# A change to a kernel

A Trainium2 kernel in raw Bass. Each change is traced through the code before it is run; then its result is given, and at the end why.

## The inputs

From the reference program:

~~~python
D_MODEL = 1024
BATCH = 1
SEQ = 256
DEPTH = 2
N_A_LAYERS = DEPTH // 2
N_B_LAYERS = DEPTH - N_A_LAYERS
PLE_DIM = 256
D_FF = 2816
EPS = 1e-6
N_SUBNORMS = 8
MLSTM_HEADS = 4
MLSTM_DV = D_MODEL // MLSTM_HEADS
MLSTM_DK = MLSTM_DV // 2
MLSTM_CHUNK = 128
MLSTM_QK_W = MLSTM_HEADS * MLSTM_DK
MLSTM_IN = 2 * MLSTM_QK_W + 2 * D_MODEL + 2 * MLSTM_HEADS
DIFF_HEAD_DIM = 64
DIFF_HEADS = D_MODEL // (2 * DIFF_HEAD_DIM)
Q_BLOCK = 128
DEPTH_2 = 1
D_CONV = D_MODEL
CONV_WIDTH = 3
N_HEADS = 16
HEAD_DIM = 64
D_ATTN = N_HEADS * HEAD_DIM
ATTN_PATTERNS = ((128, 1), (512, 4), (2048, 16))
QB = 128
IN_COLS = 4 * D_CONV + 4 * D_ATTN + 2 * D_MODEL
_drawn_inputs = setup_inputs
def setup_inputs(seed=0):
    out = dict(first_inputs(seed))
    for name, value in second_inputs(seed + 1).items():
        if name != "x":
            out[name + "_2"] = value
    return out
def setup_inputs(seed=0):
    import zlib
    import numpy as np
    out = dict(_drawn_inputs(seed))
    spreads = {}
    factors = {'norm_g_2': 8.0, 'b_merge_2': 42.401, 'final_g_2': 7.35, 'w_out_attn_2': 3.569}
    for name, (base, spread) in spreads.items():
        noise = np.random.default_rng([zlib.crc32(name.encode()), seed]).standard_normal(out[name].shape)
        drawn = base * np.exp(spread * noise) if base else spread * noise
        out[name] = jnp.asarray(drawn.astype(out[name].dtype))
    for name, factor in factors.items():
        out[name] = (out[name] * factor).astype(out[name].dtype)
    return out
~~~

## The kernel

This version passes the check below. Parts that the changes do not touch are left out, as marked.

~~~python
import math
from contextlib import ExitStack
import numpy as np
import concourse.bass as bass
from concourse import mybir
F32 = mybir.dt.float32
F32R = mybir.dt.float32r
BF16 = mybir.dt.bfloat16
I32 = mybir.dt.int32
ALU = mybir.AluOpType
ACT = mybir.ActivationFunctionType
AX = mybir.AxisListType.X
P = 128
TILES = 2
# ... lines 15 to 32 left out
MH, MDK, MDV = 4, 128, 256
DH = 8
LAM0 = 0.8 - 0.6 * math.exp(-0.3)
AH, AD = 16, 64
# ... lines 37 to 40 left out
S = {}
_at = 0
for _k, _v in _N.items():
    S[_k] = _at
# ... lines 45 to 89 left out
def program(nc, A, out):
    ctx = ExitStack()
    with ctx:
        def sb(name, shape, dt=F32):
            return ctx.enter_context(nc.sbuf_tensor(name, shape, dt))
        def sem(name):
            return ctx.enter_context(nc.semaphore(name))
# ... lines 97 to 107 left out
        ident = sb("ident", [P, P])
# ... lines 109 to 126 left out
        def area(at, *shape):
            n = int(np.prod(shape))
            assert at + n <= ARENA, (at, shape)
            v = arena[:, at:at + n]
            if len(shape) == 2:
                v = v.rearrange("p (a b) -> p a b", a=shape[0])
            if len(shape) == 3:
                v = v.rearrange("p (a b c) -> p a b c", a=shape[0], b=shape[1])
            return v
# ... lines 136 to 148 left out
        k_bounce = nc.dram_tensor("k_bounce", (4, P, 512), F32, kind="Internal").ap()
# ... lines 150 to 160 left out
        m_qn = area(2048, TILES, 512)
        m_kn = area(3072, TILES, 512)
        m_qT = area(4096, MH, 256)
        m_kT = area(5120, MH, 256)
# ... lines 165 to 168 left out
        m_PT = (area(3584, 512), area(13312, 512))
        m_C = area(2048, D)
        m_ksc = area(1280, 512)
        at = 1024
        m_g = area(at, TILES, 8)
# ... lines 174 to 179 stand in the diff
        h_qT = area(4096, 8, 256)
        h_o = area(4096, 8, TILES, P)
        h_s = area(6144, 2, TILES, 512)
        h_uT = area(8192, 2, 256, 4)
        h_zT = area(10240, 8, 256)
# ... lines 185 to 188 left out
        h_bounce = [nc.dram_tensor(f"h_bounce{w}", (6, P, P), F32, kind="Internal").ap()
# ... lines 190 to 203 left out
        h_blocks = {c: area(at, 1024) for c, at in ((0, 8192), (1, 9216), (2, 10240), (3, 11264), (7, 11264),
                                                      (9, 11264), (11, 11264), (13, 8192))}
        h_unit_bounce = {c: nc.dram_tensor(f"h_unit{c}", (8 if c < 4 else 2, P, P if c < 4 else 4 * P), F32, kind="Internal").ap() for c in H_UNITS}
# ... lines 207 to 213 left out
        acc = ctx.enter_context(nc.psum_tensor("acc", [P, TILES, D], F32))
        gu = ctx.enter_context(nc.psum_tensor("gu", [P, TILES, 512], F32))
        tb = ctx.enter_context(nc.psum_tensor("tb", [P, 2, 512], F32))
# ... lines 217 to 276 left out
        def tok(t):
            return slice(t * P, (t + 1) * P)
# ... lines 279 to 309 left out
        m_copied = sem("m_copied")
# ... lines 311 to 315 left out
        m_diag_ready = sem("m_diag_ready")
        m_spread = sem("m_spread")
        m_am_ready = sem("m_am_ready")
        m_last_rhs = sem("m_last_rhs")
        m_last_in_psum = sem("m_last_in_psum")
# ... lines 321 to 328 stand in the diff
        m_inter_in_psum = sem("m_inter_in_psum")
        m_qn_den_ready = sem("m_qn_den_ready")
        m_scores_in_psum = sem("m_scores_in_psum")
        m_p_ready = sem("m_p_ready")
        m_pt_in_psum = sem("m_pt_in_psum")
# ... lines 334 to 338 left out
        m_spread_used = sem("m_spread_used")
# ... lines 340 to 380 left out
        def _(sp):
            def small_loads():
                sp.dma_start(rows2[0:8], A["kv_norm"].rearrange("(k c) -> k c", c=P)).then_inc(rows2_landed, 16)
                sp.dma_start(rows2[8:16], A["norm_g_2"][0].rearrange("(k c) -> k c", c=P)
                             ).then_inc(rows2_landed, 16)
                sp.dma_start(rows2[16:40], A["conv_w_2"][0].rearrange("w (k c) -> (w k) c", c=P)
                             ).then_inc(rows2_landed, 16)
                sp.dma_start(p_nat, A["p"][0, 0].rearrange("(t p) c -> p t c", p=P)).then_inc(p_landed, 16)
                sp.dma_start(bg_bc[:], A["mlstm_b_gates"].broadcast_to([P, 8])).then_inc(wg_landed, 16)
                sp.dma_start(wg_raw[:], A["mlstm_w_in"][0].rearrange("(k p) c -> p k c", p=P)[:, :, 3072:3080]
                             ).then_inc(wg_landed, 16)
            def load(slot, halves):
                if slot.turn is None and slot.s == 1:
                    sp.wait_ge(x_landed[0], 16)
                    sp.dma_start(x[:, 1, :], A["x"][0, tok(1), :]).then_inc(x_landed[1], 16)
                if slot.turn is None and slot.s == 2:
                    sp.wait_ge(raw_landed[0], 32)
                if slot.turn is None and slot.s == NRAW:
                    small_loads()
                if slot.turn is None and slot.s == NRAW + 1:
                    sp.dma_start(gain_bc, A["norm_g"][0, 1].rearrange("(o d) -> o d", o=1).broadcast_to([P, D])
                                 ).then_inc(gain_landed, 16)
                if slot.turn is not None or slot.s >= NRAW:
                    sp.wait_ge(lo_ready, slot.count(-NRAW))
                for view, src in halves:
                    sp.dma_start(view, src).then_inc(raw_landed[slot.raw], 16)
            def store_keys():
                sp.wait_ge(k_blocks_turned, 2)
                for i in range(4):
                    sp.dma_start(k_bounce[i].rearrange("(j b) n -> b j n", j=4), k_blocks[32 * i:32 * i + 32]
                                 ).then_inc(k_bounced, 16)
            def load_keys():
                sp.wait_ge(k_bounced, 64)
                to = kT.rearrange("p k (t n) -> p (k t) n", t=TILES)
                for i in range(4):
                    sp.dma_start(to[:, :, 32 * i:32 * i + 32], k_bounce[i].rearrange("c (n a) -> c n a", a=32)
                                 ).then_inc(kt_landed, 16)
            def ffn(name, w_in, w_out, amid=None):
                up_src = w_in.rearrange("(k p) c -> p k c", p=P)
                down_src = w_out.rearrange("(f p) c -> p f c", p=P)
                def up(n, slot, half):
                    dst = w_raw[:, slot.raw, :].rearrange("p (k u c) -> p k u c", k=4, u=2)
                    load(slot, [(dst[:, :, u, :], up_src[:, 4 * half:4 * half + 4, bass.ds(n * CH + u * FF, CH)])
                                for u in range(2)])
                def down(n, slot):
                    dst = w_raw[:, slot.raw, :].rearrange("p (f c) -> p f c", f=2)
                    load(slot, [(dst[:, f:f + 1, :], down_src[:, bass.ds(n * 2 + f, 1), :]) for f in range(2)])
# ... lines 428 to 435 left out
                with sp.Fori(0, (NIT - 3) // 2) as i:
# ... lines 437 to 446 left out
            def store_unit(c):
                sp.wait_ge(h_unit_turned, H_UNIT_NO[c] + 2)
                run = 32 if c < 4 else 4 * 32
                pieces = h_unit_bounce[c].rearrange("n (j b) (i r) -> b (n j) i r", j=4, i=4)
                for i in range(4):
                    sp.dma_start(pieces[:, :, i, :], h_blocks[c][32 * i:32 * i + 32].rearrange("b (n r) -> b n r", r=run)
                                 ).then_inc(h_unit_stored, 16)
            def load_unit(c):
                n = H_UNITS.index(c)
                sp.wait_ge(h_unit_stored, 128 if n < 2 else 64 * (n + 1))
                if n:
                    sp.wait_ge(h_unit_landed, 16 * n)
                if c < 4:
                    to = h_turned[c].rearrange("p k (t a) -> p (k t) a", t=TILES)
                else:
                    to = h_turned[c].rearrange("p (t a) k -> p t (a k)", t=TILES)
                sp.dma_start(to, h_unit_bounce[c].rearrange("n p r -> p n r")).then_inc(h_unit_landed, 16)
            def turns_after(i):
                for c in H_LOAD_UNITS.get(i, ()):
# ... lines 466 to 471 stand in the diff
                if halves_first:
                    order = [(c, j) for j in range(2) for c in cols]
                for i, (col, j) in enumerate(order):
                    slot = At(s0 + i)
                    dst = w_raw[:, slot.raw, :].rearrange("p (k c) -> p k c", k=4)
                    load(slot, [(dst[:, 2 * k:2 * k + 2, :],
                                 src[:, 4 * j + 2 * k:4 * j + 2 * k + 2, col:col + 512]) for k in range(2)])
                    if after:
                        after(i)
            def ple(name, w_proj, w_gate):
                slot = At(S[name])
                dst = w_raw[:, slot.raw, :].rearrange("p (f c) -> p f c", f=2)
                src = w_proj.rearrange("(f p) c -> p f c", p=P)
                load(slot, [(dst[:, f, :], src[:, f, :]) for f in range(2)])
# ... lines 486 to 493 stand in the diff
            ffn("F2", A["w_ffn_in"][1, 0], A["w_ffn_out"][1, 0], amid=store_keys)
            load_keys()
            linear(S["DQ"], A["diff_w_q"][0], both)
            linear(S["DO"], A["diff_w_out"][0], both, halves_first=True)
            ffn("F3", A["w_ffn_in"][1, 1], A["w_ffn_out"][1, 1])
            ple("P1", A["w_ple_proj"][1], A["w_ple_gate"][1])
            linear(S["HI"], A["w_in_2"][0], [512 * c for c in H_ORDER], after=turns_after)
            linear(S["HC"], A["w_out_conv_2"][0], both)
            linear(S["HA"], A["w_out_attn_2"][0], both)
            linear(S["HO"], A["w_o_2"][0], both)
            for t in range(TILES):
                sp.wait_ge(out_ready, t + 1)
                sp.dma_start(out[0, tok(t), 0:512], f_out[:, t, 0:512]).then_inc(out_landed, 16)
                sp.wait_ge(out_half_ready, t + 1)
                sp.dma_start(out[0, tok(t), 512:1024], f_out[:, t, 512:1024]).then_inc(out_landed, 16)
            sp.wait_ge(out_landed, 32 * TILES)
        @block.gpsimd
        def _(pool):
# ... lines 512 to 514 left out
            pool.memset(ident[:], 0.0).then_inc(ident_ready, 1)
            pool.wait_ge(ident_ready, 1)
            pool.affine_select(out=ident[:], in_=ident[:], compare_op=ALU.not_equal, fill=1.0, base=0,
# ... lines 518 to 531 left out
            def subtract(slot):
                pool.wait_ge(hi_ready, slot.count())
                for part in range(SLOT // PART):
                    cols = slice(PART * part, PART * part + PART)
                    ins = pool.tensor_tensor(w_lo[:, slot.spl, cols], w_raw[:, slot.raw, cols],
                                             w_hi[:, slot.spl, cols].bitcast(F32), ALU.subtract)
                ins.then_inc(lo_ready, 1)
            pool.wait_ge(lo_ready, 1)
            subtract(At(1))
            pool.wait_ge(lo_ready, 3)
            for s in range(3, NSPL):
                subtract(At(s))
            pool.wait_ge(wg_split, 1)
            pool.tensor_tensor(wg_lo[:], wg_raw[:], wg_hi[:].bitcast(F32), ALU.subtract).then_inc(wg_split, 1)
            with pool.Fori(0, TOTAL // NSPL - 1) as i:
                for j in range(NSPL):
                    subtract(At(NSPL + j, i))
            for s in range(TOTAL - TOTAL % NSPL, TOTAL):
                subtract(At(s))
        @block.scalar
        def _(act):
            linked = [0]
            def link(ins):
                linked[0] += 1
                ins.then_inc(act_link, 1)
                act.wait_ge(act_link, linked[0])
            def round_hi(slot):
# ... lines 559 to 561 left out
                nc.scalar.copy(w_hi[:, slot.spl, :], w_raw[:, slot.raw, :]).then_inc(hi_ready, 1)
# ... lines 563 to 583 left out
            def t_hi(q, t, halves=(0, 1)):
# ... lines 585 to 588 left out
                for half in halves:
# ... lines 590 to 592 left out
                    if q == "F2":
                        act.wait_ge((tile0_used, slot_used)[t], S["F2"])
                        act.wait_ge(xf_scaled, half + 1)
                        nc.scalar.copy(hi, xF[:, 4 * half:4 * half + 4, tok(t)]).then_inc(t_hi_ready, 1)
                        continue
                    if q in GAIN:
                        act.wait_ge(t_scaled, scaled_units(u))
                        nc.scalar.copy(hi, b).then_inc(t_hi_ready, 1)
# ... lines 601 to 606 left out
                    else:
                        nc.scalar.copy(hi, b).then_inc(t_hi_ready, 1)
# ... lines 609 to 633 left out
            def ffn(name, following):
# ... lines 635 to 638 left out
                def iteration(n, a, has_down):
# ... lines 640 to 658 left out
                    if n < NIT - 1:
                        silu(1)
                        if n == 0 and name == "F0":
# ... lines 662 to 664 left out
                            nc.scalar.copy(wg_hi[:], wg_raw[:]).then_inc(wg_split, 1)
# ... lines 666 to 716 left out
                def by_rows(n, i, a):
# ... lines 718 to 724 left out
                    for j in range(2):
                        act.wait_ge(h_ready, i * 4 + (2 * NIT * f + 2 * n + j + 1))
                        nc.scalar.copy(h_rows(n)[0][:, j, :], up_rows(j)[:, 0:2 * P]).then_inc(row_hi_ready, 1)
# ... lines 728 to 731 left out
            def p_hi(layer):
                act.wait_ge(pt_in_psum, layer + 1)
                nc.scalar.copy(pT_hi, (acc[:, 1, 0:512], tb[:, 1, :])[layer].rearrange("p (k c) -> p k c", k=2)
# ... lines 735 to 760 left out
            def mlstm():
                m, s0 = PRE["MI"], S["MI"]
# ... lines 763 to 766 left out
                nc.scalar.activation(m_l, m_e, ACT.Ln, bias=1.0).then_inc(m_softlog, 1)
                for j in range(4, 8):
                    ahead(At(s0 + j))
                act.wait_ge(m_am_ready, 1)
                for h in range(MH):
                    ins = nc.scalar.activation(m_am[:, 0, tok(h)], m_am[:, 0, tok(h)], ACT.Exp,
# ... lines 773 to 785 stand in the diff
                for h in range(MH):
                    ins = nc.scalar.activation(m_am[:, 1, tok(h)], m_am[:, 1, tok(h)], ACT.Exp,
                                               bias=m_negmx[:, 4 + h:5 + h])
# ... lines 789 to 795 stand in the diff
                nc.scalar.copy(m_C.rearrange("p (a b) -> p a b", a=2), gu[:]).then_inc(m_state_ready, 1)
                def output_gate(c, t):
                    act.wait_ge((tile0_used, slot_used)[t], s0 + 2 * c + 2)
                    nc.scalar.activation(pair(c, t), pair(c, t), ACT.Sigmoid,
                                         scale=rstd[:, 2 * m + t:2 * m + t + 1]).then_inc(m_o_gate, 1)
                def turned_p(t):
                    act.wait_ge(m_pt_in_psum, t + 1)
                    nc.scalar.copy(m_PT[t], tb[:, t, :]).then_inc(m_pt_ready, 1)
                def head_sums(t):
# ... lines 805 to 809 left out
                    for h in range(MH):
# ... lines 811 to 823 left out
                t_hi("MO", 0)
                head_sums(1)
                output_gate(5, 1)
                t_hi("MO", 1)
                load_gain(A["norm_g"][0, 3])
                out_linear("MO", "F1")
            def diff():
# ... lines 831 to 854 left out
                def turned(i):
# ... lines 856 to 858 left out
                    nc.scalar.copy(difT[:, i % 2, :], tb[:, 1, 0:256]).then_inc(d_dt_ready, 1)
# ... lines 860 to 919 left out
            def hybrid():
# ... lines 921 to 923 left out
                def store_heads(m):
                    act.wait_ge(h_blocks_turned, 2 * m + 2)
                    pieces = h_bounce[m % 2].rearrange("n (j b) (i a) -> b (n j) i a", j=4, i=4)
# ... lines 927 to 937 left out
                def step(k):
# ... lines 939 to 943 left out
                    if h < AH:
                        act.wait_ge(h_negmax, h + 1)
                        at = 0
# ... lines 947 to 952 left out
                for c in range(20):
# ... lines 954 to 966 left out
                    if c == 15:
                        act.wait_ge(h_scores, AH)
                        act.dma_start(h_bm[0], A["b_merge_2"][:, 0:D].broadcast_to([P, D])).then_inc(h_bm_landed, 16)
# ... lines 970 to 979 left out
                act.dma_start(h_bm[1], A["b_merge_2"][:, D:2 * D].broadcast_to([P, D])).then_inc(h_bm_landed, 16)
# ... lines 981 to 1021 left out
            act.dma_start(x[:, 0, :], A["x"][0, tok(0), :]).then_inc(x_landed[0], 16)
            act.dma_start(rows1, A["norm_g"].rearrange("l n (k c) -> (l n k) c", c=P)).then_inc(rows1_landed, 16)
# ... lines 1024 to 1053 left out
            act.dma_start(p_nat, A["p"][1, 0].rearrange("(t p) c -> p t c", p=P)).then_inc(p_landed, 16)
            act.dma_start(lamv, A["diff_lambda"][0].rearrange("(o a) d -> o (a d)", o=1).broadcast_to([P, 256])
                          ).then_inc(d_landed, 16)
            act.dma_start(subln, A["diff_subln"].rearrange("o d -> d o")).then_inc(d_landed, 16)
# ... lines 1058 to 1075 left out
        def _(dve):
            linked = [0]
            def link(ins):
                linked[0] += 1
                ins.then_inc(dve_link, 1)
                dve.wait_ge(dve_link, linked[0])
            v = nc.vector
            def rsqrt_steps(sums, mean, z, tmp, inv_n, root=None):
                link(v.tensor_scalar(mean, sums, inv_n, EPS, ALU.mult, ALU.add))
                link(v.tensor_scalar(z.bitcast(I32), mean.bitcast(I32), -0.5, MAGIC, ALU.mult, ALU.add))
                for c in (3.0, 12.0, 768.0):
# ... lines 1087 to 1089 left out
                    else:
                        link(v.tensor_tensor(tmp, z, mean, ALU.mult))
                        link(v.tensor_tensor(tmp, tmp, z, ALU.mult))
                        to = z if root is None or c < 768.0 else root
# ... lines 1094 to 1101 left out
            def t_units(q, t, halves=(0, 1), amid=None):
                def scale(u):
# ... lines 1104 to 1106 left out
                    kc, to = (b.rearrange("p (k c) -> p k c", k=4)
                              for b in (t_bank(q, t, u % 2), scaled_bank(q, t, u % 2)))
                    v.tensor_tensor(to, kc, gain_of(q, u % 2), ALU.mult).then_inc(t_scaled, 1)
                def low(u):
                    half = u % 2
                    dve.wait_ge(t_hi_ready, u + 1)
                    to = (slice(4 * half, 4 * half + 4), tok(t))
# ... lines 1114 to 1122 left out
                    else:
                        v.tensor_tensor(xT_lo[:, to[0], to[1]], b, hi, ALU.subtract).then_inc(t_lo_ready, 1)
# ... lines 1125 to 1138 left out
            def boundary(name, gain_no, weight, last_slot, following, before=None, between=None):
                n = POST[name]
                dve.wait_ge(gain_landed, 16 * gain_no)
                for t in range(TILES):
# ... lines 1143 to 1148 left out
                    for half in range(2):
# ... lines 1150 to 1156 left out
                        v.scalar_tensor_tensor(x[:, t, cols], y, weight * ZS, x[:, t, cols],
                                               ALU.mult, ALU.add).then_inc(x_ready, 1)
# ... lines 1159 to 1173 left out
            def ffn(name, gain_no, following):
# ... lines 1175 to 1202 left out
                def iteration(n):
# ... lines 1204 to 1221 left out
                    if n < NIT - 1:
# ... lines 1223 to 1225 left out
                        v.tensor_tensor(hT_lo, tb[:, 0, :].rearrange("p (k c) -> p k c", k=2),
                                        hT_hi.bitcast(F32), ALU.subtract).then_inc(ht_lo_ready, 1)
                        return
                    def hidden_lo(t):
                        dve.wait_ge(ht_hi_ready, turned_count(f, n, t))
                        v.tensor_tensor((hT_lo, xT_lo)[t][:, 0:2, tok(t)],
                                        tb[:, t, 0:2 * P].rearrange("p (k c) -> p k c", k=2),
                                        (hT_hi, xT_hi)[t][:, 0:2, tok(t)].bitcast(F32), ALU.subtract
# ... lines 1234 to 1237 left out
                def skewed_two():
# ... lines 1239 to 1243 left out
                    def low(n):
                        dve.wait_ge(ht_hi_ready, turned_count(f, n))
                        v.tensor_tensor(hT_lo, tb[:, 0, :].rearrange("p (k c) -> p k c", k=2),
                                        hT_hi.bitcast(F32), ALU.subtract).then_inc(ht_lo_ready, 1)
# ... lines 1248 to 1270 left out
            def p_lo(layer):
                dve.wait_ge(pt_hi_ready, layer + 1)
                v.tensor_tensor(pT_lo, (acc[:, 1, 0:512], tb[:, 1, :])[layer].rearrange("p (k c) -> p k c", k=2),
                                pT_hi.bitcast(F32), ALU.subtract).then_inc(pt_lo_ready, 1)
# ... lines 1275 to 1280 left out
            def mlstm():
                m, s0 = PRE["MI"], S["MI"]
# ... lines 1283 to 1285 left out
                def take(c):
                    for t in range(TILES):
                        dve.wait_ge((tile0_used, slot_used)[t], s0 + 2 * c + 2)
                        dst = (m_qn[:, t, :], m_kn[:, t, :], m_v[:, t, 0:512], m_v[:, t, 512:1024])[c]
                        if c == 1:
                            v.tensor_scalar(dst, pair(c, t), r(t), float(MDK) ** -0.5, ALU.mult, ALU.mult
                                            ).then_inc(m_copied, 1)
                        else:
                            v.tensor_scalar(dst, pair(c, t), r(t), None, ALU.mult).then_inc(m_copied, 1)
# ... lines 1295 to 1298 left out
                for t in range(TILES):
                    ins = v.scalar_tensor_tensor(m_g[:, t, :], tb[:, 1, 8 * t:8 * t + 8], r(t), bg_bc[:],
                                                 ALU.mult, ALU.add)
                link(ins)
                li, f = m_g[:, :, 0:MH], m_g[:, :, MH:2 * MH]
                v.scalar_tensor_tensor(m_e.rearrange("p (t h) -> p t h", t=2), f, -1.0, f, ALU.mult, ALU.max).then_inc(m_absf, 1)
                take(1)
                dve.wait_ge(m_softlog, 1)
# ... lines 1307 to 1316 stand in the diff
                                    m_a[:, 4 * t:4 * t + 4].unsqueeze(2).broadcast_to([P, MH, P]),
                                    ALU.mult).then_inc(m_diag_ready, 1)
                def causal_max(t):
                    dve.wait_ge(m_spread, t + 1)
                    v.tensor_tensor(m_am[:, t, :].rearrange("p (h c) -> p h c", h=MH),
                                    tb[:, 0, :].rearrange("p (h c) -> p h c", h=MH),
# ... lines 1323 to 1348 stand in the diff
                                m_exp0[:, 4:8].unsqueeze(2).broadcast_to([P, MH, P]), ALU.mult
                                ).then_inc(m_ksc_ready, 1)
                def heads(ap):
                    return ap.rearrange("p (h c) -> p h c", h=MH)
                def per_head(ap):
                    return ap.unsqueeze(2).broadcast_to([P, MH, MDV])
                def weigh(t):
# ... lines 1356 to 1358 left out
                    v.tensor_reduce(m_den[:, 4 * t:4 * t + 4], heads(m_am[:, t, :]), AX, ALU.add
# ... lines 1360 to 1365 left out
                v.tensor_tensor(m_qn_den, acc[:, 1, 516:520], m_exp1[:, 4:8], ALU.mult).then_inc(m_qn_den_ready, 1)
                dve.wait_ge(m_inter_in_psum, 2)
                link(v.tensor_tensor(heads(m_h[:, 1, :]), gu[:].rearrange("p a (b c) -> p (a b) c", b=2),
                                     per_head(m_exp1[:, 4:8]), ALU.mult))
                weigh(1)
                dve.wait_ge(m_p_ready, 2)
                link(v.tensor_tensor(m_den[:, 4:8], m_den[:, 4:8], m_qn_den, ALU.add))
                link(v.scalar_tensor_tensor(m_den, m_den, -1.0, m_den, ALU.mult, ALU.max))
                link(v.tensor_tensor(m_den[:, 0:4], m_den[:, 0:4], m_exp0[:, 0:4], ALU.max))
                link(v.tensor_tensor(m_den[:, 4:8], m_den[:, 4:8], m_exp1[:, 0:4], ALU.max))
                v.reciprocal(m_rden, m_den).then_inc(m_rden_ready, 1)
                dve.wait_ge(m_rden_ready, 1)
                def second_h():
                    dve.wait_ge(m_num_in_psum, 2)
                    for half in range(2):
                        ins = v.tensor_tensor(gu[:, half, :], acc[:, half, 0:512],
                                              m_h[:, 1, 512 * half:512 * half + 512], ALU.add)
# ... lines 1383 to 1392 left out
                for t in range(TILES):
                    c = slice(4 * t, 4 * t + 4)
                    if t:
                        dve.wait_ge(t_lo_ready, 4 * T["MO"] + 2)
# ... lines 1397 to 1401 left out
                    for h in range(MH):
# ... lines 1403 to 1410 left out
                    t_units("MO", t)
                boundary("MO", 3, 1.0, S["MO"] + 3, "F1")
# ... lines 1413 to 1504 left out
            def hybrid():
# ... lines 1506 to 1511 left out
                def step(k):
# ... lines 1513 to 1523 left out
                    if 0 <= h < AH:
# ... lines 1525 to 1533 left out
                        to = h_pb[(h // 2) % 2][:, 3 * (h % 2):3 * (h % 2) + 3, :].rearrange("p n (j a) -> p n j a", j=4)
                        v.transpose(to, s.rearrange("p (n j b) -> p n j b", n=3, j=4)).then_inc(h_blocks_turned, 1)
                    h = k - 5
                    if 0 <= h < AH:
                        dve.wait_ge(h_pv_in_psum, h + 1)
                        at = AD * (h % 2)
# ... lines 1540 to 1543 left out
                def turn_unit(c):
                    if c in H_BLOCKS_FREE:
                        dve.wait_ge(h_unit_stored, 64 * (H_UNITS.index(H_BLOCKS_FREE[c]) + 1))
                    for t in range(TILES):
                        dve.wait_ge(h_evac, H_EVAC[c] - 1 + t)
                        if c < 4:
                            to = h_blocks[c].rearrange("p (k t j a) -> p t k j a", t=TILES, j=4, a=32)[:, t]
                        else:
                            to = h_blocks[c].rearrange("p (t j a k) -> p t k j a", t=TILES, j=4, a=32)[:, t]
# ... lines 1553 to 1591 left out
                def gate_before_sigmoid(c, t):
# ... lines 1593 to 1595 left out
                    v.scalar_tensor_tensor(g, bank(c, t), r(t), h_bm[c // 18][:, 512 * (c % 2):512 * (c % 2) + 512],
                                           ALU.mult, ALU.add).then_inc(h_gpre, 1)
# ... lines 1598 to 1619 left out
                for t in range(TILES):
                    gate_before_sigmoid(18, t)
                    gate_before_sigmoid(19, t)
                    for half in range(2):
                        dve.wait_ge(t_hi_ready, 4 * T["HC"] + 2 * t + half + 1)
                        at = (slice(4 * half, 4 * half + 4), tok(t))
                        v.tensor_tensor(xT_lo[:, at[0], at[1]], h_zT[:, at[0], at[1]],
                                        xT_hi[:, at[0], at[1]].bitcast(F32), ALU.subtract).then_inc(t_lo_ready, 1)
# ... lines 1628 to 1635 left out
                for t in range(TILES):
# ... lines 1637 to 1639 left out
                    v.tensor_tensor(h_m[:, t, :], h_m[:, t, :], h_ga[:, t, :], ALU.add).then_inc(h_m_ready, 1)
# ... lines 1641 to 1715 left out
            for g, dst in enumerate((kn, v_sh)):
                if g:
                    dve.wait_ge(kv_copied, 4)
                    for t in range(TILES):
                        to = k_blocks.rearrange("p j (k t a) -> p t k j a", t=TILES, a=32)[:, t]
# ... lines 1721 to 1750 left out
        def _(pe):
# ... lines 1752 to 1833 left out
            def t_units(q, t, src, wait, halves=(0, 1)):
# ... lines 1835 to 1850 left out
            def ffn(name, following):
                f, s0 = FFN_NO[name], S[name]
                def gate_up_rows(n, i, a):
                    for half in range(2):
                        slot = a.plus(half)
                        pe.wait_ge(lo_ready, slot.count())
                        for part, pair_of in enumerate((gate_rows, up_rows)):
# ... lines 1858 to 1861 left out
                            def high(k, j):
                                at = 512 * k + 256 * part + P * j
# ... lines 1864 to 1866 left out
                            def low(k, j):
                                at = 512 * k + 256 * part + P * j
# ... lines 1869 to 1970 left out
            def turn_p(layer):
                pe.wait_ge(p_landed, 16 * (layer + 1))
                dst = (acc[:, 1, 0:512], tb[:, 1, :])[layer]
                for k in range(2):
                    for t in range(TILES):
                        ins = nc.tensor.transpose(dst[:, 256 * k + P * t:256 * k + P * t + P],
                                                  p_nat[:, t, tok(k)], ident[:])
# ... lines 1978 to 1992 left out
            def mlstm():
                s0 = S["MI"]
                def chunk(c, amid={}):
                    if c >= 3:
                        pe.wait_ge(m_copied, 2 * (c - 3) + 2)
                    for i in range(2 * TILES):
                        j, t = (i % 2, i // 2) if c == 5 else (i // 2, i % 2)
                        across_tile(At(s0 + 2 * c + j), j, t, pair(c, t))
                        if i in amid:
                            amid[i]()
                by_tile(s0, 4, "MI", pair, (lambda: t_of_x("MI", 1), None))
# ... lines 2004 to 2010 left out
                def turn_gates():
                    pe.wait_ge(m_gt_ready, 1)
                    for t in range(TILES):
                        ins = nc.tensor.transpose(tb[:, 1, 8 * t:8 * t + 8], m_gT[:, tok(t)], ident[0:8, 0:8])
# ... lines 2015 to 2018 left out
                chunk(2, {0: turn_gates, 3: cumulate})
                def spread(t):
                    pe.wait_ge(m_diag_ready, t + 1)
                    if t:
                        pe.wait_ge(m_am_ready, t)
                    mm(tb[:, 0, :], ones, m_diag, start=True, stop=True).then_inc(m_spread, 1)
                chunk(3, {0: lambda: spread(0)})
                pe.wait_ge(m_last_rhs, 1)
# ... lines 2027 to 2043 stand in the diff
                def turn_weighted(t):
                    pe.wait_ge(m_p_ready, t + 1)
                    for h in range(MH):
                        ins = nc.tensor.transpose(tb[:, t, tok(h)], m_am[:, t, tok(h)], ident[:])
                    ins.then_inc(m_pt_in_psum, 1)
                def numerator(t, dst):
                    pe.wait_ge(m_pt_ready, t + 1)
                    for h in range(MH):
                        ins = mm(dst(h), m_PT[t][:, tok(h)], m_v[:, t, MDV * h:MDV * h + MDV],
# ... lines 2053 to 2055 left out
                def state():
                    pe.wait_ge(m_ksc_ready, 1)
                    pe.wait_ge(m_copied, 8)
                    for h in range(MH):
                        ins = mm(cs[:, h, :], m_ksc[:, tok(h)], m_v[:, 0, MDV * h:MDV * h + MDV],
                                 start=True, stop=True)
                    ins.then_inc(m_state_in_psum, 1)
                    for h in range(MH):
# ... lines 2064 to 2070 stand in the diff
                                 start=True, stop=True)
                    ins.then_inc(m_inter_in_psum, 1)
                    for h in range(MH):
                        ins = mm(cs[:, h, :], m_qT[:, h, tok(1)], m_C[:, MDV * h:MDV * h + MDV],
                                 start=True, stop=True)
                    ins.then_inc(m_inter_in_psum, 1)
                def scores_and_state():
# ... lines 2078 to 2082 left out
                    turn_weighted(0)
                def first_numerator():
                    pe.wait_ge(m_p_ready, 2)
                    numerator(0, lambda h: cs[:, h, :])
                    turn_weighted(1)
                    pe.wait_ge(m_qn_den_ready, 1)
# ... lines 2089 to 2095 stand in the diff
                chunk(5, {0: first_numerator, 1: second_numerator, 2: lambda: t_of_h(0)})
                pe.wait_ge(m_h_ready, 1)
                by_tile(S["MO"], 4, "MO", acc_outs, (lambda: t_of_h(1), lambda: t_of_x("F1", 0)))
            def diff():
                s0 = S["DQ"]
# ... lines 2101 to 2121 left out
                def turn_q(t, half):
                    pe.wait_ge(d_qn_ready, 2 * t + half + 1)
                    for k in range(4):
                        ins = nc.tensor.transpose(acc[:, t, 512 * half + P * k:512 * half + P * k + P],
                                                  qn[:, t, tok(4 * half + k)], ident[:])
                    ins.then_inc(d_pl_in_psum, 1)
                def scores(i):
# ... lines 2129 to 2135 left out
                    for k, h in enumerate(hh):
# ... lines 2137 to 2141 left out
                def turn(i):
# ... lines 2143 to 2145 left out
                    for k in range(2):
                        ins = nc.tensor.transpose(tb[:, 1, tok(k)], dif[:, i % 2, tok(k)], ident[:])
                    ins.then_inc(d_dt_in_psum, 1)
                def values(i):
                    t, hh = d_step(i)
                    pe.wait_ge(d_dt_ready, i + 1)
                    if t == 0:
                        for k, h in enumerate(hh):
# ... lines 2154 to 2310 left out
            def turn_gains(part):
                if part == 1:
                    pe.wait_ge(rows1_landed, 16)
                    nc.tensor.transpose(acc[:, 0, 0:P], rows1, ident[:]).then_inc(gcol_in_psum, 1)
# ... lines 2315 to 2364 left out
~~~

## The check

Each version is built for the chip and then run in the instruction-level simulator with its race detector on. The run must end, and the outputs must be finite and agree with the reference within bounds. A version can fail by a data race, a semaphore race, a deadlock, NaN or inf, wrong values, a read of memory that it has not written, or a refusal by the build. The simulator fills memory that was never written with NaN and refuses most reads of bytes that still belong to an earlier tile.

## Change 1, to the kernel above

~~~diff
--- before.py
+++ after.py
@@ -174,6 +174,8 @@
         (m_e, m_l, m_lf, m_b, m_a, m_mx, m_negmx, m_last, m_lrow, m_exp0, m_exp1, m_den, m_rden, m_hssq, m_hmean,
          m_hz, m_prev, m_n, m_qn_den) = (area(at + 16 + 8 * i, 8 if i < 16 else 4) for i in range(19))
         m_diag = area(1280, 512)
+        m_blocks = [area(at, 1024) for at in (10240, 11264)]
+        m_bounce = [nc.dram_tensor(f"m_bounce{i}", (8, P, P), F32, kind="Internal").ap() for i in range(2)]
         m_gT = arena[0:8, 1280:1536]
         h_v = area(0, TILES, D)
         h_kT = area(2048, 8, 256)
@@ -321,8 +323,11 @@
         m_exps = sem("m_exps")
         m_exped = sem("m_exped")
         m_w_ready = sem("m_w_ready")
-        m_pl_in_psum = sem("m_pl_in_psum")
-        m_pl_ready = sem("m_pl_ready")
+        m_qk_turned = sem("m_qk_turned")
+        m_q_stored = sem("m_q_stored")
+        m_k_stored = sem("m_k_stored")
+        m_q_landed = sem("m_q_landed")
+        m_k_landed = sem("m_k_landed")
         m_ksc_ready = sem("m_ksc_ready")
         m_state_in_psum = sem("m_state_in_psum")
         m_state_ready = sem("m_state_ready")
@@ -466,6 +471,22 @@
                     load_unit(c)
                 for c in H_STORE_UNITS.get(i, ()):
                     store_unit(c)
+            def store_qk(i):
+                sp.wait_ge(m_qk_turned, 2 * i + 2)
+                pieces = m_bounce[i].rearrange("n (j b) (i a) -> b (n j) i a", j=4, i=4)
+                for q in range(4):
+                    sp.dma_start(pieces[:, :, q, :], m_blocks[i][32 * q:32 * q + 32].rearrange("b (n a) -> b n a", a=32)
+                                 ).then_inc((m_q_stored, m_k_stored)[i], 16)
+            def load_qk(i):
+                sp.wait_ge((m_q_stored, m_k_stored)[i], 64)
+                sp.dma_start((m_qT, m_kT)[i].rearrange("p h (t a) -> p (h t) a", t=TILES),
+                             m_bounce[i].rearrange("n p a -> p n a")).then_inc((m_q_landed, m_k_landed)[i], 16)
+            def after_mi(i):
+                if i >= 10:
+                    store_qk(i - 10)
+            def after_mo(i):
+                if i < 2:
+                    load_qk(i)
             def linear(s0, w, cols, halves_first=False, after=None):
                 src = w.rearrange("(k p) c -> p k c", p=P)
                 order = [(c, j) for c in cols for j in range(2)]
@@ -486,8 +507,8 @@
                 linear(S[name] + 1, w_gate, (0, 512))
             both = (0, 512)
             ffn("F0", A["w_ffn_in"][0, 0], A["w_ffn_out"][0, 0])
-            linear(S["MI"], A["mlstm_w_in"][0], [512 * c for c in range(6)])
-            linear(S["MO"], A["mlstm_w_out"][0], both)
+            linear(S["MI"], A["mlstm_w_in"][0], [512 * c for c in range(6)], after=after_mi)
+            linear(S["MO"], A["mlstm_w_out"][0], both, after=after_mo)
             ffn("F1", A["w_ffn_in"][0, 1], A["w_ffn_out"][0, 1])
             ple("P0", A["w_ple_proj"][0], A["w_ple_gate"][0])
             linear(S["KV"], A["w_kv"], [512 * c for c in range(4)])
@@ -773,13 +794,6 @@
                                                bias=m_negmx[:, h:h + 1])
                 ins.then_inc(m_w_ready, 1)
                 ahead(At(s0 + 8))
-                def turned_qk(i):
-                    for w in (2 * i, 2 * i + 1):
-                        act.wait_ge(m_pl_in_psum, w + 1)
-                        dst = (m_qT, m_kT)[w // 2][:, :, tok(w % 2)]
-                        nc.scalar.copy(dst, tb[:, w % 2, :].rearrange("p (h c) -> p h c", h=MH)
-                                       ).then_inc(m_pl_ready, 1)
-                turned_qk(0)
                 act.wait_ge(m_exps, 1)
                 nc.scalar.activation(m_exp0, m_exp0, ACT.Exp).then_inc(m_exped, 1)
                 act.wait_ge(m_am_ready, 2)
@@ -789,7 +803,6 @@
                 ins.then_inc(m_w_ready, 1)
                 act.wait_ge(m_exps, 2)
                 nc.scalar.activation(m_exp1, m_exp1, ACT.Exp).then_inc(m_exped, 1)
-                turned_qk(1)
                 ahead(At(s0 + 9))
                 ahead(At(s0 + 10))
                 act.wait_ge(m_state_in_psum, 1)
@@ -1307,10 +1320,17 @@
                 v.scalar_tensor_tensor(m_lf.rearrange("p (t h) -> p t h", t=2), f, 0.0,
                                        m_l.rearrange("p (t h) -> p t h", t=2), ALU.min, ALU.subtract
                                        ).then_inc(m_logf, 1)
+                dve.wait_ge(m_copied, 4)
+                for i, src in enumerate((m_qn, m_kn)):
+                    for t in range(TILES):
+                        to = m_blocks[i].rearrange("p (h t j a) -> p t h j a", h=MH, t=TILES, j=4)[:, t]
+                        v.transpose(to, src[:, t, :].rearrange("p (h j b) -> p h j b", h=MH, j=4)
+                                    ).then_inc(m_qk_turned, 1)
+                b_psum, l_psum, top, m_mx1 = (tb[:, 1, at:at + n] for at, n in ((16, 8), (24, 8), (64, 4), (68, 4)))
                 dve.wait_ge(m_cum, 1)
-                link(v.tensor_copy(m_b, tb[:, 1, 16:24]))
+                link(v.tensor_copy(m_b, b_psum))
                 link(v.tensor_tensor(m_a.rearrange("p (t h) -> p t h", t=2), li,
-                                     m_b.rearrange("p (t h) -> p t h", t=2), ALU.subtract))
+                                     b_psum.rearrange("p (t h) -> p t h", t=2), ALU.subtract))
                 def diag(t):
                     v.tensor_tensor(m_diag.rearrange("p (h c) -> p h c", h=MH),
                                     ident[:].unsqueeze(1).broadcast_to([P, MH, P]),
@@ -1323,26 +1343,25 @@
                                     causal[:, 0:P].unsqueeze(1).broadcast_to([P, MH, P]), ALU.add
                                     ).then_inc(m_spread_used, 1)
                     dve.wait_ge(m_spread_used, t + 1)
-                    link(v.tensor_reduce(m_mx[:, 4 * t:4 * t + 4],
+                    link(v.tensor_reduce((m_last[:, 4:8], top)[t],
                                          m_am[:, t, :].rearrange("p (h c) -> p h c", h=MH), AX, ALU.max))
                 diag(0)
                 take(2)
                 causal_max(0)
-                v.tensor_scalar(m_negmx[:, 0:4], m_mx[:, 0:4], -1.0, None, ALU.mult).then_inc(m_am_ready, 1)
-                link(v.tensor_copy(m_last[:, 0:4], m_b[:, 0:4]))
-                v.tensor_copy(m_last[:, 4:8], m_mx[:, 0:4]).then_inc(m_last_rhs, 1)
+                v.tensor_copy(m_last[:, 0:4], b_psum[:, 0:4]).then_inc(m_last_rhs, 1)
+                v.tensor_scalar(m_negmx[:, 0:4], m_last[:, 4:8], -1.0, None, ALU.mult).then_inc(m_am_ready, 1)
                 diag(1)
                 take(3)
                 dve.wait_ge(m_last_in_psum, 1)
-                link(v.tensor_copy(m_lrow, tb[:, 1, 24:32]))
+                link(v.tensor_copy(m_lrow[:, 4:8], l_psum[:, 4:8]))
+                link(v.scalar_tensor_tensor(m_exp0[:, 0:4], b_psum[:, 0:4], -1.0, m_last[:, 4:8], ALU.mult, ALU.subtract))
+                v.tensor_tensor(m_exp0[:, 4:8], m_a[:, 0:4], l_psum[:, 4:8], ALU.subtract).then_inc(m_exps, 1)
+                link(v.tensor_tensor(m_prev, l_psum[:, 0:4], m_lrow[:, 4:8], ALU.add))
                 causal_max(1)
-                link(v.scalar_tensor_tensor(m_exp0[:, 0:4], m_b[:, 0:4], -1.0, m_mx[:, 0:4], ALU.mult, ALU.subtract))
-                v.tensor_tensor(m_exp0[:, 4:8], m_a[:, 0:4], m_lrow[:, 4:8], ALU.subtract).then_inc(m_exps, 1)
-                link(v.tensor_tensor(m_prev, m_lrow[:, 0:4], m_lrow[:, 4:8], ALU.add))
-                link(v.tensor_tensor(m_mx[:, 4:8], m_mx[:, 4:8], m_prev, ALU.max))
-                v.tensor_scalar(m_negmx[:, 4:8], m_mx[:, 4:8], -1.0, None, ALU.mult).then_inc(m_am_ready, 1)
-                link(v.scalar_tensor_tensor(m_exp1[:, 0:4], m_b[:, 4:8], -1.0, m_mx[:, 4:8], ALU.mult, ALU.subtract))
-                v.tensor_tensor(m_exp1[:, 4:8], m_prev, m_mx[:, 4:8], ALU.subtract).then_inc(m_exps, 1)
+                link(v.tensor_tensor(m_mx1, top, m_prev, ALU.max))
+                v.tensor_scalar(m_negmx[:, 4:8], m_mx1, -1.0, None, ALU.mult).then_inc(m_am_ready, 1)
+                link(v.scalar_tensor_tensor(m_exp1[:, 0:4], m_mx1, -1.0, m_b[:, 4:8], ALU.mult, ALU.subtract))
+                v.tensor_tensor(m_exp1[:, 4:8], m_prev, m_mx1, ALU.subtract).then_inc(m_exps, 1)
                 dve.wait_ge(m_exped, 1)
                 v.tensor_tensor(m_ksc.rearrange("p (h c) -> p h c", h=MH),
                                 m_kn[:, 0, :].rearrange("p (h c) -> p h c", h=MH),
@@ -2027,17 +2046,13 @@
                 mm(tb[:, 1, 24:32], last_row, m_last, start=True, stop=True).then_inc(m_last_in_psum, 1)
                 spread(1)
                 pe.wait_ge(m_last_in_psum, 1)
-                def turn_qk(i):
-                    pe.wait_ge(m_spread_used, 2)
-                    for w in (2 * i, 2 * i + 1):
-                        if i:
-                            pe.wait_ge(m_pl_ready, w - 1)
-                        for h in range(MH):
-                            ins = nc.tensor.transpose(tb[:, w % 2, tok(h)], (m_qn, m_kn)[i][:, w % 2, tok(h)],
-                                                      ident[:])
-                        ins.then_inc(m_pl_in_psum, 1)
                 def scores(t):
-                    pe.wait_ge(m_pl_ready, 3 + t)
+                    if t == 0:
+                        pe.wait_ge(m_spread_used, 2)
+                    else:
+                        pe.wait_ge(m_exps, 2)
+                    pe.wait_ge(m_q_landed, 16)
+                    pe.wait_ge(m_k_landed, 16)
                     for h in range(MH):
                         ins = mm(tb[:, t, tok(h)], m_qT[:, h, tok(t)], m_kT[:, h, tok(t)], start=True, stop=True)
                     ins.then_inc(m_scores_in_psum, 1)
@@ -2064,7 +2079,6 @@
                         ins = mm(acc[:, 1, 512 + h:513 + h], m_ksc[:, tok(h)], ones[:, 0:1], start=True, stop=True)
                     ins.then_inc(m_state_in_psum, 1)
                 def on_state():
-                    pe.wait_ge(m_pl_ready, 4)
                     pe.wait_ge(m_state_ready, 2)
                     for h in range(MH):
                         ins = mm(acc[:, 1, 516 + h:517 + h], m_qT[:, h, tok(1)], m_n[:, h:h + 1],
@@ -2089,7 +2103,7 @@
                 def second_numerator():
                     pe.wait_ge(m_gain_ready, 2)
                     numerator(1, lambda h: acc[:, h // 2, MDV * (h % 2):MDV * (h % 2) + MDV])
-                chunk(4, {0: lambda: turn_qk(0), 1: lambda: turn_qk(1), 2: scores_and_state,
+                chunk(4, {2: scores_and_state,
                           3: on_state_and_scores})
                 def t_of_h(t):
                     t_units("MO", t, lambda k: m_h[:, t, tok(k)], lambda half: pe.wait_ge(m_y_ready, t + 1))
~~~

### Trace

1. Hunks in order.
 - h1 adds `m_blocks` (arena columns 10240..11263 and 11264..12287) and two DRAM `m_bounce` tensors (8,128,128).
 - h2 swaps two semaphores for five.
 - h3 adds SP `store_qk`, `load_qk`, `after_mi`, `after_mo`.
 - h4 hooks them onto the MI and MO loads.
 - h5 and h6 drop ACT's `turned_qk`.
 - h7 adds four DVE transposes per trip set and names `b_psum`, `l_psum`, `top`, `m_mx1` in `tb[:, 1]`, at columns 16, 24, 64 and 68.
 - h8 reorders the gate arithmetic, reading PSUM and putting the tile-1 maximum in PSUM.
 - h9 drops PE `turn_qk` and gives `scores` new waits.
 - h10 drops `pe.wait_ge(m_pl_ready, 4)`. h11 drops the two chunk-4 callbacks.

2. Layout of the turned q and k. The source view is `p (h j b)`, the target `p (h t j a)`. A 32x32 block transpose gives block[32i+b, h, t, j, a] = src[token 32i+a, 128h+32j+b]. `store_qk` for q sends rows 32q.. as `b (n a)`, with n = (h t j), 32 runs of 32. The DRAM side `b (n j) i a` has n = (h t), 8 by 4 = 32 runs. So bounce[(h,t), 32j+b, 32q+a] holds feature 32j+b of token 32q+a. `load_qk` reads `n p a -> p n a` into `p (h t) a`, so m_qT[d, h, 128t+tok]. First n=0 is h0,t0; middle n=3 is h1,t1; last n=7 is h3,t1. This is what `m_qT[:, h, tok(t)]` expects.

3. Are the DMA waits full? `m_qk_turned` reaches 2 after q's tiles and 4 after k's, matching `2 * i + 2`. Each store semaphore gets 4 x 16 = 64, and the load waits 64. Each load gives 16 on its own semaphore and `scores` waits 16 on both. The Trainium skill's DMA page says that only the full count means all data landed; these waits all take it, and no two streams share one.

4. Do the transposes read finished data? `dve.wait_ge(m_copied, 4)` stands before them. `take` increments twice per c, and takes 0 and 1 come first (the call of `take(0)` is in lines left out; `take(1)` is printed). The total of 8 agrees with `state`'s `m_copied, 8`.

5. Could m_qn or m_kn be overwritten before the transposes read them? `m_C` covers 2048..3071, `m_PT[0]` covers 3584..4095. ACT writes `m_C` after `m_state_in_psum`, which follows `m_ksc_ready` from DVE, later than the transposes. Moreover, the `scores` waits on landed data chain back through `m_qk_turned`. `m_PT[0]` follows `m_p_ready` likewise. Both are ordered.

6. Could SP deadlock? MI has 12 loads, i = 0..11. Trip 10 loads, then waits `m_qk_turned` 2; trip 11 loads, then waits 4. The transposes need takes 0 and 1 and the gates, and `turn_gates` sits in chunk 2 at slot s0+4. Nothing there needs load 11.
 MO load 0 is slot s0+12 and load 1 is s0+13, each waiting on `slot.count(-NRAW)`. NRAW's value is left out, but the branches for slots 1 and 2 ahead of the `slot.s >= NRAW` wait suggest at least 3. Then s0+13 needs the split of s0+10 at most. ACT issues `ahead(At(s0 + 9))` and `ahead(At(s0 + 10))` before `act.wait_ge(m_state_in_psum, 1)`, and the `act.wait_ge` lines printed before them in `mlstm` wait only on DVE products. These come from `spread(1)`, issued before chunk 4. PE stalls in `scores` only after chunk 4's i = 2, so slots through s0+8 are consumed. No cycle appears.

7. PSUM bank 1 under the new reads. DVE copies `b_psum[:, 0:4]` and increments `m_last_rhs`. Only then does PE run `mm(tb[:, 1, 24:32], last_row, m_last, ...)`. Between that increment and `dve.wait_ge(m_last_in_psum, 1)`, DVE does the negation from `m_last` (SBUF), `diag(1)` and `take(3)`; none names tb bank 1 in the printed lines. The `start=True` clears bits and not data, so `b_psum` survives, as the Trainium skill's PSUM page states.

8. Does m_last hold its max before the matmul? The reduce into `m_last[:, 4:8]` is inside `link(...)`, and the copy to 0:4 carries the increment. Both halves are ready.

9. Bank 1 after that. `causal_max(1)` writes `top`, then `m_mx1` at 68..71. The next PE write there is `scores(1)`, now behind `pe.wait_ge(m_exps, 2)`. The second `m_exps` increment is on the last reader of `m_mx1`. Bank 0 for `scores(0)` waits `m_spread_used` 2, the second read by `causal_max`. The two removed ACT copies leave no other reader. `turn_weighted(1)` comes after scores(1) and `m_p_ready`.

10. On the chip, two PSUM tensor inputs in one VectorE instruction would read the second as zeros. Each pair: li with `b_psum`; `b_psum` with `m_last`; `m_a` with `l_psum`; `l_psum` with the copied `m_lrow`; `top` with `m_prev`; `m_mx1` with `m_b`; `m_prev` with `m_mx1`. Each has one PSUM input, and all writes are fp32.

11. Arithmetic and links. exp1's first half was -b - mx and is now -mx - b, equal. exp0's half before `m_exps` 1 is linked. `m_prev`, `m_mx1` and `m_lrow[:, 4:8]` are linked. `m_lrow[:, 0:4]` and `m_mx` are no longer written; no printed line reads them.

12. Moved waits. `on_state` reads `m_qT` at tile 1 with no wait on landing. The `scores_and_state` callback at i = 2 precedes it at i = 3, and its name implies scores(0), which waits both landings; its lines are left out. `m_spread_used` moved into scores. `m_ksc` over `m_diag` at 1280 is still behind `m_spread` 2 on DVE.

13. Is 10240..12287 free? The offsets of `m_v`, `m_am`, `m_h` are in lines left out. Anything written after PE's scores is ordered behind the stores by `m_k_landed`. Only `m_v` or `m_am` there would collide, and the printed lines do not show it. The old tenants of 4096..6143, now written earlier by SP, are equally unseen, though SP runs only after DVE's takes of MI.

14. Weighing. No printed line shows a fault. The riskiest new access is DVE's use of tb bank 1 for the tile-1 maximum beside PE's `scores(1)`, closed by `pe.wait_ge(m_exps, 2)`. The remaining risks are the unseen arena neighbours of `m_blocks` and the value of NRAW. The forecast is a pass.

Verdict before the run: it passes the check (chance of passing: 80 in 100).

### Result

The version passed the check. It also gave the right result on a Trainium2 chip.

## Why change 1 passed

A near version failed with a semaphore race:

~~~text
SemaphoreRace: SP (I-239) waits for semaphore $178 m_qk_stored >= 64, which can be met by SP (I-223) (incremented it to 16), SP (I-224) (incremented it to 32), SP (I-225) (incremented it to 48), SP (I-226) (incremented it to 64) and also by SP (I-231) (incremented it to 80), SP (I-232) (incremented it to 96), SP (I-233) (incremented it to 112), SP (I-234) (incremented it to 128): on hardware the wait may pass after either.
~~~

From that version to this one:

~~~diff
--- before.py
+++ after.py
@@ -325,5 +325,6 @@
         m_w_ready = sem("m_w_ready")
         m_qk_turned = sem("m_qk_turned")
-        m_qk_stored = sem("m_qk_stored")
+        m_q_stored = sem("m_q_stored")
+        m_k_stored = sem("m_k_stored")
         m_q_landed = sem("m_q_landed")
         m_k_landed = sem("m_k_landed")
@@ -476,7 +477,7 @@
                 for q in range(4):
                     sp.dma_start(pieces[:, :, q, :], m_blocks[i][32 * q:32 * q + 32].rearrange("b (n a) -> b n a", a=32)
-                                 ).then_inc(m_qk_stored, 16)
+                                 ).then_inc((m_q_stored, m_k_stored)[i], 16)
             def load_qk(i):
-                sp.wait_ge(m_qk_stored, 64 * (i + 1))
+                sp.wait_ge((m_q_stored, m_k_stored)[i], 64)
                 sp.dma_start((m_qT, m_kT)[i].rearrange("p h (t a) -> p (h t) a", t=TILES),
                              m_bounce[i].rearrange("n p a -> p n a")).then_inc((m_q_landed, m_k_landed)[i], 16)
~~~

The place that broke in the near version is the handover from `store_qk` to `load_qk` on SP. All eight store DMAs are issued before the first `load_qk`: `after_mi` stores q at trip 10 and k at trip 11, and `after_mo` loads only afterwards. With one `m_qk_stored`, q's four stores raise it to 64 and k's four to 128, all possibly in flight together. The message says that the wait for 64 can be met by I-223 to I-226 and also by I-231 to I-234. So k's completions could release q's load before q's bytes are in `m_bounce[0]`.

The rule is on the skill's DMA page: completion is not FIFO per issuing engine, and two DMAs in flight that share a semaphore can fill each other's count. Here `.then_inc((m_q_stored, m_k_stored)[i], 16)` and `sp.wait_ge((m_q_stored, m_k_stored)[i], 64)` give each tensor its own count. 4 x 16 = 64 is the whole total, so the wait passes only when all four of its stores have landed.

Downstream, `scores` waits 16 on both `m_q_landed` and `m_k_landed`, and its tile-1 write to `tb` waits `m_exps` 2, after DVE's last read of `m_mx1`. The pass on the chip agrees.

The trace in hindsight. Step 3 decided it: each store semaphore totals 64 and serves one stream. It named the shared-count hazard, though step 14 ranked the PSUM reuse as riskier.

Step 9's phrase "The two removed ACT copies leave no other reader" holds for bank 0, of which it speaks: `turned_qk(0)` and `turned_qk(1)` made four copies, two from each bank of `tb`. The step is loose on bank 1: `causal_max(1)` writes `top`, but `m_mx1` is written by the `ALU.max` instruction after it. Its conclusion stands.

Step 6 inferred NRAW from branches, and its count of PE's progress rested partly on left-out lines. Step 12 guessed the start of `scores_and_state` from its name. Step 13 left the arena neighbours of `m_blocks` open, and its "only after DVE's takes of MI" is shown by the printed waits for takes 0 and 1 alone (`dve.wait_ge(m_copied, 4)`). The passing run found no race, deadlock or wrong value from these; the chip's right result adds support for the values there.

To carry over. When several DMAs are issued before the first wait on them, give each group that is awaited separately its own semaphore and wait for that group's full total; issue order on SP does not make a shared count safe.
